# A change to a kernel

A Trainium2 kernel in raw Bass. Each change is traced through the code before it is run; then its result is given, and at the end why.

## The inputs

From the reference program:

~~~python
D_MODEL = 1024
BATCH = 1
SEQ = 256
DEPTH = 2
N_META = 16
D_ATTN = D_MODEL // 2
D_RNN = D_MODEL - D_ATTN
N_HEADS = 8
QK_NOPE = 64
QK_ROPE = 32
QK_HEAD = QK_NOPE + QK_ROPE
V_HEAD = D_ATTN // N_HEADS
Q_LORA = 384
KV_LORA = 256
ROPE_BASE = 10000.0
N_RNN_BLOCKS = 8
RNN_BLOCK = D_RNN // N_RNN_BLOCKS
CONV_W = 4
LRU_C = 8.0
D_FF = 2816
N_EXPERTS = 8
TOP_K = 2
D_FF_EXPERT = 1408
Q_BLOCK = 128
EPS = 1e-6
N_DENSE = (DEPTH + 1) // 2
N_MOE = DEPTH // 2
SPLITS = (Q_LORA, Q_LORA + KV_LORA, Q_LORA + KV_LORA + QK_ROPE, Q_LORA + KV_LORA + QK_ROPE + D_RNN)
D_IN = Q_LORA + KV_LORA + QK_ROPE + 2 * D_RNN
kernel_name = "hymba_mla_rglru_moe_trunk"
~~~

The reference program's inputs, by name, type and shape:

~~~text
x: float32 [1, 256, 1024]
positions: int32 [1, 256]
meta_tokens: float32 [16, 1024]
norm_mix_g: float32 [2, 1024]
w_in: float32 [2, 1024, 1696]
q_norm_g: float32 [2, 384]
w_uq: float32 [2, 384, 768]
kv_norm_g: float32 [2, 256]
w_ukv: float32 [2, 256, 1024]
q_head_g: float32 [2, 96]
k_head_g: float32 [2, 96]
conv_w: float32 [2, 4, 512]
conv_b: float32 [2, 512]
w_a: float32 [2, 8, 64, 64]
b_a: float32 [2, 512]
w_i: float32 [2, 8, 64, 64]
b_i: float32 [2, 512]
lru_lambda: float32 [2, 512]
attn_out_g: float32 [2, 512]
rnn_out_g: float32 [2, 512]
w_out: float32 [2, 1024, 1024]
norm_ffn_g: float32 [2, 1024]
ffn_w_gate: float32 [1, 1024, 2816]
ffn_w_up: float32 [1, 1024, 2816]
ffn_w_down: float32 [1, 2816, 1024]
router_w: float32 [1, 1024, 8]
moe_w_gate: float32 [1, 8, 1024, 1408]
moe_w_up: float32 [1, 8, 1024, 1408]
moe_w_down: float32 [1, 8, 1408, 1024]
~~~

## The kernel

This version passes the check below. Parts that the changes do not touch are left out, as marked.

~~~python
import concourse.bass as bass
from concourse import mybir
from concourse.alu_op_type import AluOpType as ALU
from contextlib import ExitStack, contextmanager
import numpy as np
F32 = mybir.dt.float32
F32R = mybir.dt.float32r
I32 = mybir.dt.int32
U32 = mybir.dt.uint32
ACT = mybir.ActivationFunctionType
AX = mybir.AxisListType
P = 128
# ... lines 13 to 16 left out
DEPTH = 2
DH2 = D // 2
CH = DH2 // P
NH, NOPE, ROPE = 8, 64, 32
# ... lines 21 to 23 left out
QC, KVC = QL // P, KVL // P
D_IN = QL + KVL + ROPE + 2 * DH2
CONV = 4
FF = 2816
FC = FF // P
NE, FE = 8, 1408
# ... lines 30 to 34 left out
SPL = 4
# ... lines 36 to 51 left out
C_LAST = C_TOK + 2
# ... lines 53 to 102 left out
class Block:
    def __init__(self, bank, order, before, per_order=0, per_before=0):
        self.bank, self.order, self.before = bank, order, before
        self.per_order, self.per_before = per_order, per_before
    def ready(self, i=0):
        return self.order + 1 + self.per_order * i
    def emptied(self, i=0):
        return self.before + self.per_before * i
class Plan:
    def __init__(self):
        self.order, self.before, self.blocks, self.turn = 0, [0] * 8, {}, 0
    def add(self, name, bank=None):
        if bank is None:
            bank, self.turn = self.turn % 4, self.turn + 1
        self.blocks[name] = Block(bank, self.order, self.before[bank])
        self.order += 1
        self.before[bank] += 1
    def loop(self, name, banks, times):
        per = [banks.count(b) for b in range(8)]
        for j, b in enumerate(banks):
# ... lines 123 to 128 left out
        self.eng, self.sem, self.base, self.n = eng, sem, 0, 0
# ... lines 130 to 144 left out
XR0 = QL + KVL + ROPE
W_IN_COLS = [(0, QL), (QL, KVL + ROPE), (XR0, GC), (XR0 + GC, GC), (XR0 + DH2, GC), (XR0 + DH2 + GC, GC)]
CHUNK_OF_IN = [0, 1, 2, 3, 6, 7]
UQ, UKV, WO = 4, 5, 8
W_IN_PIECES = [(0, m * P, P) for m in range(QC)] + [(1, 0, P), (1, P, P), (1, KVL + ROPE - QKH, QKH)]
W_IN_PIECES += [(j, m * P, P) for j in range(2, 6) for m in range(2)]
IN_BLOCKS = [("q", c) for c in range(QC)] + [("kv", 0), ("kv", 1), ("kr", 0)]
IN_BLOCKS += [("xr", c) for c in range(CH)] + [("gt", c) for c in range(CH)]
NB = len(IN_BLOCKS)
N_IN = NB - QC + PARTS
ATTENTION = [[("gt", 1), ("scores", 0), ("scores", 1), ("scores", 2), ("gt", 2), ("gt", 3), ("meta", 0),
              ("values", 0), ("values", 1), ("values", 2)],
             [("gt", 1), ("scores", 1), ("scores", 2), ("gt", 2), ("gt", 3), ("values", 1), ("values", 2)]]
OUT_BANK = (7, 4, 5)
VAR_AT = 8
AHEAD = 2
WARM = 5
P_BANK = (6, 7, 2)
GT_BANK = ((6, 5, 4, 7), (6, 5, 4, 5))
N_FF = 2 * (FF // GC) + KD
MIX0 = [0, PER_MIX + N_FF]
# ... lines 166 to 171 stand in the diff
        def add(*name, bank=None):
            pl.add((l, *name), bank)
        for k, (n, c) in enumerate(IN_BLOCKS[:NB - CH]):
            add(n, c, bank={("kv", 1): 6, ("kr", 0): 7}.get((n, c)))
            if k == QC - 1:
                add("n1part", bank=4)
            if k == QC:
                add("n1ss", bank=4)
            if (n, c) == ("xr", 1):
                add("latss", bank=4)
            if (n, c) == ("xr", 3):
# ... lines 183 to 197 stand in the diff
        for j in range(2):
            add("kn", j)
        add("v", 0, bank=6)
        for j in range(2, NH // 2):
            add("kn", j)
        add("qkss", bank=4)
        add("v", 1, bank=5)
        add("v", 2, bank=7)
# ... lines 206 to 208 left out
        for what, t in ATTENTION[l]:
            if what == "scores":
                for h in range(NH if t else 1):
                    add("s", t, h, bank=None if t else 6)
            elif what == "gt":
                add("gt", t, bank=GT_BANK[l][t])
            elif what == "meta":
                add("p", t, META, bank=6)
            elif what == "values":
                if t:
                    for i, h in enumerate(items(t)):
# ... lines 220 to 234 left out
        if l == 0:
            for j, b in enumerate((0, 1, 2, 3)):
# ... lines 237 to 274 left out
def build(nc, ins, out):
    pl = plan_blocks()
    B = pl.blocks
    positions = ins["positions"]
    with ExitStack() as ctx:
        def sem(name):
            return ctx.enter_context(nc.semaphore(name))
        def sb(name, shape, dt=F32, to=ctx):
            return to.enter_context(nc.sbuf_tensor(name, shape, dt))
        ps = ctx.enter_context(nc.psum_tensor("ps", [P, 8, 512], F32))
# ... lines 285 to 290 left out
        u32 = sb("u32", [P, KD, T])
# ... lines 292 to 305 left out
        gdiag = sb("gdiag", [P, 2, CH, P])
        hba = sb("hba", [P, DEPTH * CH])
        hbi = sb("hbi", [P, DEPTH * CH])
# ... lines 309 to 320 left out
        xr = sb("xr", [P, CH, T + CONV - 1], to=mixer)
        gt = sb("gt", [P, CH, T], to=mixer)
        xc = sb("xc", [P, CH, T], to=mixer)
        ta = sb("ta", [P, CH, T], to=mixer)
        tb = sb("tb", [P, CH, T], to=mixer)
        kr = sb("kr", [P, 3, T], to=mixer)
        qT = sb("qT", [P, NH, T], to=mixer)
        kT = sb("kT", [P, NH, T], to=mixer)
        vt = sb("vt", [P, 3, DH2], to=mixer)
        other = ExitStack()
        ksq = sb("ksq", [P, NH, T], to=other)
# ... lines 332 to 390 left out
        filled = sem("filled")
        emptied = [sem(f"emptied{b}") for b in range(8)]
# ... lines 393 to 418 left out
        lat_done = sem("lat_done")
        krg_done = sem("krg_done")
        krsq_done = sem("krsq_done")
        xc_done = sem("xc_done")
        ti_done = sem("ti_done")
# ... lines 424 to 439 left out
        n2_filled = sem("n2_filled")
        n2_part = sem("n2_part")
        n2_root = sem("n2_root")
        n1_root = sem("n1_root")
        rn_power = sem("rn_power")
        qscale_done = sem("qscale_done")
        sc_done = sem("sc_done")
        exp_done = sem("exp_done")
# ... lines 448 to 453 stand in the diff
        sgff = sem("sgff")
        aff_done = sem("aff_done")
        ahi_done = sem("ahi_done")
        alo_done = sem("alo_done")
        angle = sem("angle")
        sine = sem("sine")
        splus = sem("splus")
        splus_e = sem("splus_e")
# ... lines 462 to 489 left out
        def col(name, l, k=0, rows=slice(0, P)):
            first, per = ROWS[name]
            n = first + l * per + k
            return vec[rows, n:n + 1]
        def fill(eng, b, i=0):
            if b.before or b.per_before:
                if isinstance(b.emptied(i), int) and b.emptied(i) == 0:
                    return
                eng.wait_ge(emptied[b.bank], b.emptied(i))
        def bank(b, rows=slice(0, P), cols=slice(0, T)):
            return ps[rows, b.bank, cols]
# ... lines 501 to 512 left out
        def later(k):
            return [PARTS + 3] if k == 0 else [k + SPL + 1] if k >= QC else []
# ... lines 515 to 552 left out
        def matmul3(pe, dst, w, xs, start, stop, swap=False):
# ... lines 554 to 564 left out
        def _(sp):
# ... lines 566 to 570 left out
            def mixer_loads(l):
                pieces = {0: 4, 1: 7, 2: 9, 3: 11, 6: 13, 7: 15, 8: 17, 9: 19, 10: 21, 11: 23}
                for j in range(PER_MIX):
# ... lines 574 to 601 left out
                    if j == 3:
                        if l:
                            sp.wait_ge(filled, B[0, "wi", CH - 1].ready())
# ... lines 605 to 634 left out
            def expert_loads(done):
                with sp.Fori(0, NE) as e:
                    for j in range(PER_EXPERT):
                        n = MOE0 + j
                        freed(n, need_lo=MOES0 + 2 * (j - RAW + 1) + EP * (e + done))
                        if j < 8:
                            hf, kind, kk = j // 4, j // 2 % 2, j % 2
# ... lines 642 to 659 left out
        def _(pool):
# ... lines 661 to 667 left out
            pool.tensor_scalar(hbi[:, :], vec[:, fi:fi + n], 0.5, None, ALU.mult).then_inc(hba_done, 1)
# ... lines 669 to 720 left out
            for l in range(DEPTH):
                pool.wait_ge(lat_done, 5 * l + 5)
# ... lines 723 to 747 left out
                if l == 0:
                    pool.wait_ge(filled, B[l, "p", 0, META].ready())
# ... lines 750 to 800 left out
        def _(act):
# ... lines 802 to 812 left out
            def split(s, land, src, i=0, chunks=0):
# ... lines 814 to 819 left out
                elif s >= SPL:
# ... lines 821 to 823 left out
                    else:
                        act.wait_ge(filled, piece_used(s - SPL) + 2 * chunks * i)
                act.activation(placed(whi, s, src), src, ACT.Copy).then_inc(hi_done, 1)
            def mix(l, *js):
                for j in js:
                    split(SPLIT0[l] + j, *mix_piece(l, j))
            def ff(c, i=0, chunks=0):
                split(FFS0 + c, *ff_piece(c), i, chunks)
            def take(b, dst, func=ACT.Copy, rows=slice(0, P), cols=slice(0, T), done=None, i=0, **kw):
                act.wait_ge(filled, b.ready(i))
                act.activation(dst, bank(b, rows, cols), func, **kw).then_inc(emptied[b.bank], 1)
            def chunk(phase, c, c0, split_it=True):
                act.wait_ge(h_done, KD * phase + c + 1)
                l, g = divmod(phase, 2)
                if split_it:
                    act.activation(uhi[:, c, c0:T], hT[:, c, c0:T], ACT.Copy,
                                   scale=col(("norm_mix_g", "norm_ffn_g")[g], l, c)).then_inc(uhi_done, 1)
                dst = u32 if split_it else qT
                act.activation(dst[:, c, c0:T], hT[:, c, c0:T], ACT.Square).then_inc(nsq_done, 1)
            def root_all(b, dst, n, done):
                act.wait_ge(filled, b.ready())
                act.activation(dst, bank(b), ACT.Sqrt, bias=eps[:, :], scale=1.0 / n).then_inc(emptied[b.bank], 1)
                act.wait_ge(emptied[b.bank], b.before + 1)
                mark().then_inc(done, 1)
            def root_rows(b, rows):
                act.wait_ge(filled, b.ready())
# ... lines 850 to 853 left out
            def first_high(c):
                act.wait_ge(x_in[c // 2], 16)
                act.activation(uhi[:, c, :], hT[:, c, :], ACT.Copy, scale=col("norm_mix_g", 0, c)).then_inc(uhi_done, 1)
            def first_squares(cs):
                for c in cs:
                    act.activation(u32[:, c, :], hT[:, c, :], ACT.Square).then_inc(nsq_done, 1)
            def tables():
                act.wait_ge(angle, 1)
                act.activation(sinT[:, :], rope[:, 2, :], ACT.Sin).then_inc(sine, 1)
                act.wait_ge(angle, 2)
                act.activation(cosT[:, :], rope[:, 3, :], ACT.Sin).then_inc(sine, 1)
                act.wait_ge(splus, 1)
                act.activation(spt[:, 1, :], spt[:, 0, :], ACT.Exp, scale=-1.0).then_inc(splus_e, 1)
# ... lines 867 to 870 left out
            def tokens_high(hf):
                for t in range(2):
                    b = B["ut", t, hf]
                    act.wait_ge(filled, b.ready())
                    v = slice(t * D + hf * 512, t * D + hf * 512 + 512)
                    act.activation(uhi[:, :, :].rearrange("p k t -> p (k t)")[:, v], ps[:, b.bank, :], ACT.Copy)                       .then_inc(tok_hi, 1)
            act.wait_ge(vec_in, 16)
            for m in range(PARTS):
                first_high(2 * m)
                first_high(2 * m + 1)
                mix(0, m)
            first_squares(range(KD))
            mix(0, PARTS, PARTS + 1, PARTS + 2)
            for l in range(DEPTH):
                c0 = first_token(l)
                if l:
                    mix(l, 0, 1)
                    chunk(2, KD - 2, 0)
                    chunk(2, KD - 1, 0)
                    mix(l, 2, 3, PARTS, PARTS + 1, PARTS + 2)
                take(B[l, "n1part"], rsb[:, :])
                root_all(B[l, "n1ss"], rsb[:, :], ROPE * D, n1_root)
                for k, (name, c) in enumerate(IN_BLOCKS[:NB - CH]):
                    if (name, c) == ("xr", 2):
                        root_rows(B[l, "latss"], 2 * ROPE)
                    if name == "xr" and c == 0:
                        act.wait_ge(cq_raw, 6 * l + 6)
                        act.activation(u32[:, 0:QC, :], cq[:, :, :], ACT.Square).then_inc(squares, 1)
                        act.activation(u32[:, QC:QC + KVC, :], ckv[:, :, :], ACT.Square).then_inc(squares, 1)
                        act.activation(kr[NOPE:QKH, 2, :], kr[NOPE:QKH, 0, :], ACT.Square).then_inc(krsq_done, 1)
                    mix(l, *later(k))
                    if (name, c) == ("xr", 2):
# ... lines 903 to 914 stand in the diff
                        act.wait_ge(filled, b.ready())
# ... lines 916 to 932 stand in the diff
                    for c in range(CH):
                        n = l * CH + c
                        act.activation(xr[:, c, 0:T], ta[:, c, :], ACT.Exp, bias=nsp4[:, n:n + 1], scale=nsp4[:, n:n + 1])
                    mark().then_inc(decay_done, 1)
                    act.wait_ge(decay_done, l + 1)
                def decay_tanh():
                    for c in range(CH):
                        n = l * CH + c
                        act.activation(ta[:, c, :], ta[:, c, :], ACT.Tanh, bias=sp4[:, n:n + 1], scale=sp4[:, n:n + 1])\
                           .then_inc(th_done, 1)
# ... lines 943 to 951 stand in the diff
                act.wait_ge(s_done, l + 1)
                act.activation(ta[:, :, :], ta[:, :, :], ACT.Sqrt, scale=0.25).then_inc(root_done, 1)
                for t in range(3):
                    value_block(t)
                b = B[l, "qrt"]
                act.wait_ge(filled, b.ready())
                for t in range(3):
                    n = TILES[t][1]
                    heads_at = ps[0:n, b.bank, P * t:P * t + P].rearrange("p (g i) -> p g i", i=ROPE)[:, :, 0:2]
                    q = act.activation(rt[0:n, t, :].rearrange("p (g i) -> p g i", i=2), heads_at, ACT.Copy, scale=QKH ** -0.5)
# ... lines 962 to 964 left out
                def gate_square(c):
                    act.wait_ge(gt_done, CH * l + c + 1)
                    act.activation(ta[:, c, :], gt[:, c, :], ACT.Square).then_inc(gsq_done, 1)
                def gate_tanh(c):
                    act.wait_ge(ginner, CH * l + c + 1)
                    act.activation(ta[:, c, :], ta[:, c, :], ACT.Tanh, scale=0.7978845608028654 * 0.044715).then_inc(gtanh, 1)
                def rnn_square(c):
                    act.wait_ge(rnn_done, CH * l + c + 1)
                    act.activation(ta[:, c, :], xc[:, c, :], ACT.Square).then_inc(squares, 1)
                def exponential(t, h):
                    lead, n = TILES[t]
                    keys = lead + n
                    act.activation(scores[t][0:n, h, 0:keys], scores[t][0:n, h, 0:keys], ACT.Exp,
                                   bias=small[0:n, t, 1, h:h + 1], accum_out=small[0:n, t, 2, h:h + 1]).then_inc(exp_done, 1)
                def turned(t, h):
                    b = B[l, "p", t, h]
                    act.wait_ge(filled, b.ready())
                    if h >= 3:
                        act.wait_ge(pv_done, SUMS0[l, t] + h - 2)
                    act.activation(pT[:, h % 3, 0:t * P], ps[:, b.bank, 0:t * P], ACT.Copy).then_inc(emptied[b.bank], 1)
                def out_high(t):
                    lead, n = TILES[t]
                    b = B[l, "ot", t]
                    act.wait_ge(filled, b.ready())
                    turns = ps[:, b.bank, :].rearrange("p (c n) -> p c n", n=P)[:, :, 0:n]
                    act.activation(mx[:, 0, :, lead:lead + n], turns, ACT.Copy).then_inc(mixhi, CH)
                def rn_high(c):
                    act.wait_ge(rnn_done, CH * l + c + 1)
                    act.activation(rnh[:, c, c0:T], xc[:, c, c0:T], ACT.Copy, scale=col("rnn_out_g", l, c)).then_inc(mixhi, 1)
                def exponentials(t, after=None):
                    act.wait_ge(sc_done, len(tiles(0)) * l + tiles(l).index(t) + 1)
# ... lines 996 to 1024 left out
                act.wait_ge(filled, b.ready())
# ... lines 1026 to 1075 left out
                if l == 0:
# ... lines 1077 to 1079 left out
                    act.activation(rsb[:, :], ps[:, 4, 0:T], ACT.Copy).then_inc(n2_part, 1)
                    act.wait_ge(n2_filled, 2)
                    act.activation(rsb[:, :], ps[:, 4, 0:T], ACT.Sqrt, bias=eps[:, :], scale=1.0 / (ROPE * D)).then_inc(n2_root, 1)
                    def tanh_gate(k):
                        act.wait_ge(gs_done, k)
                        act.activation(tff[:, :, :], gsf[:, :, :], ACT.Tanh, scale=0.5).then_inc(sgff, 1)
                    with act.Fori(0, 5) as i:
                        for g in range(2):
# ... lines 1088 to 1094 left out
                            act.activation(ahi[:, bass.ds(4 * i + 2 * g, 2), :], aff[:, :, :], ACT.Copy).then_inc(ahi_done, 1)
# ... lines 1096 to 1101 left out
                    act.activation(ahi[:, 20:22, :], aff[:, :, :], ACT.Copy).then_inc(ahi_done, 1)
# ... lines 1103 to 1111 left out
            def experts(p):
                e0 = NE * p
                base = [XB[b] * NE * p for b in range(2)]
                def tokens(low, i):
                    for b in range(4):
                        act.wait_ge(xg_full, 8 * PAIRS * p + 4 * low + b + 1 + 8 * i)
                        act.activation((xel if low else xeh)[:, 2 * b:2 * b + 2, :, :],
                                       ps[:, b, :].rearrange("p (k h n) -> p k h n", k=2, h=2), ACT.Copy).then_inc(xg_free, 1)
                def result(e, side, early=False):
# ... lines 1121 to 1124 left out
                    act.activation(ysb[:, side, :], ps[:, 4:6, :].rearrange("p b n -> p (b n)"), ACT.Copy,
                                   scale=slotg[:, side, 0:1]).then_inc(y_done, 1)
                def expert(e, half, gathers, more, first=False):
                    n0 = [base[bk] + XB[bk] * e for bk in range(2)]
                    used = W0 + EP * (e + e0)
                    def sigmoid(hf, width):
                        act.wait_ge(w_used, used + 8 * hf + 4)
                        act.wait_ge(slot_done, e + e0 + 1)
                        act.activation(sg[:, 0:2 * width].rearrange("p (b n) -> p b n", b=2), ps[:, 0:2, 0:width],
                                       ACT.Tanh, scale=slotg[:, half, 1:2]).then_inc(sg_done, 1)
                    def turned(k0, bks):
                        for bk, cnt, blk in bks:
                            act.wait_ge(xr_full[bk], n0[bk] + blk)
                            act.activation(heh[:, k0:k0 + cnt, :], ps[:, 6 + bk, 0:cnt * P].rearrange("p (k n) -> p k n", k=cnt),
                                           ACT.Copy).then_inc(xr_hi[bk], 1)
# ... lines 1140 to 1178 left out
                for hf in range(2):
# ... lines 1180 to 1184 left out
                    act.activation(ysb[:, 1, v], ps[:, 4 + hf, :], ACT.Copy, scale=slotg[:, 1, 0:1])                       .then_inc(y_done if hf else half_done, 1)
# ... lines 1186 to 1194 left out
        def _(dve):
            ch = Chain(dve, d_link)
            link = ch.link
            dve.memset(gdiag[:, :, :, :], 0.0).then_inc(zeroed, 1)
# ... lines 1199 to 1212 left out
            def mix(l, *js):
                for j in js:
                    lo(SPLIT0[l] + j, *mix_piece(l, j))
# ... lines 1216 to 1224 left out
            def low_chunk(phase, c, c0):
                l, g = divmod(phase, 2)
                dve.wait_ge(uhi_done, KD * phase + c + 1)
                dve.scalar_tensor_tensor(ulo[:, c, c0:T], hT[:, c, c0:T], col(("norm_mix_g", "norm_ffn_g")[g], l, c),
                                         uhi[:, c, c0:T].bitcast(F32), ALU.mult, ALU.subtract).then_inc(ulo_done, 1)
            dve.wait_ge(vec_in, 16)
            for m in range(PARTS):
                low_chunk(0, 2 * m, 0)
                low_chunk(0, 2 * m + 1, 0)
                mix(0, m)
            for m in range(PARTS):
                dve.wait_ge(x_in[m], 16)
            dve.engine_nop().then_inc(h_done, KD)
            mix(0, PARTS, PARTS + 1, PARTS + 2)
            for l in range(DEPTH):
                c0 = first_token(l)
                if l:
                    mix(l, 2, 3, PARTS, PARTS + 1, PARTS + 2)
# ... lines 1243 to 1245 left out
                def scaled(name, c):
                    b = B[l, name, c]
                    r = slice(NOPE, QKH) if name == "kr" else slice(0, P)
                    dst = {"q": cq[:, c % QC, :], "kv": ckv[:, c % KVC, :], "kr": kr[r, 0, :], "xr": xr[:, c, CONV - 1:],
                           "gt": gt[:, c, :]}[name]
                    dve.wait_ge(filled, b.ready())
                    dve.tensor_tensor(dst, bank(b, r), rsb[r, :], ALU.mult).then_inc(emptied[b.bank], 1)
                    dve.wait_ge(emptied[b.bank], b.before + 1)
                def convolution(c):
                    cw = [vec[:, ROWS["conv_w"][0] + (l * CONV + j) * CH + c:][:, 0:1] for j in range(CONV)]
                    link(dve.tensor_scalar(xc[:, c, :], xr[:, c, 0:T], cw[0], col("conv_b", l, c), ALU.mult, ALU.add))
                    for j in range(1, CONV):
                        q = dve.scalar_tensor_tensor(xc[:, c, :], xr[:, c, j:j + T], cw[j], xc[:, c, :], ALU.mult, ALU.add)
                        if j < CONV - 1:
                            link(q)
                    q.then_inc(xc_done, 1)
                for k, (name, c) in enumerate(IN_BLOCKS[:NB - CH]):
                    if (name, c) == ("xr", 0):
                        link(dve.memset(xr[:, :, 0:CONV - 1], 0.0))
                    scaled(name, c)
                    if name != "xr":
                        dve.engine_nop().then_inc(cq_raw, 1)
                    if (name, c) == ("xr", CH - 1):
                        for bc, lat, g, cs in (("cqbc", cq, "q_norm_g", QC), ("kvbc", ckv, "kv_norm_g", KVC)):
                            b = B[l, bc]
                            dve.wait_ge(filled, b.ready())
                            for m in range(cs):
# ... lines 1273 to 1285 stand in the diff
                def gelu_gate(c):
                    scaled("gt", c)
                    dve.engine_nop().then_inc(gt_done, 1)
                gelu_gate(0)
                mix(l, *(j for k in range(NB - SPL - CH + 1, NB - CH - 1) for j in later(k)))
                dve.wait_ge(ti_done, l + 1)
                dve.wait_ge(xc_done, CH * (l + 1))
                link(dve.scalar_tensor_tensor(tb[:, :, :], tb[:, :, :], 1.0, xc[:, :, :], ALU.add, ALU.mult))
                decay = xr[:, :, 0:T]
# ... lines 1295 to 1298 left out
                dve.wait_ge(filled, b.ready())
                dve.wait_ge(krsq_done, l + 1)
                if not l:
                    dve.wait_ge(sine, 2)
# ... lines 1303 to 1306 left out
                for j in range(2):
                    b = B[l, "rot", j]
                    dve.wait_ge(filled, b.ready())
                    dve.tensor_tensor(ksq[:, 6 + j, :], bank(b), sinT[:, :], ALU.mult).then_inc(emptied[b.bank], 1)
                    link(dve.tensor_tensor(ksq[:, 4 + j, :], ksq[:, 4 + j, :], cosT[:, :], ALU.mult))
                    for i in range(4):
                        g = slice(ROPE * i, ROPE * (i + 1))
                        q = dve.tensor_tensor(qT[r, 4 * j + i, :], ksq[g, 6 + j, :], ksq[g, 4 + j, :], ALU.add)
                    if j == 0:
# ... lines 1316 to 1321 stand in the diff
                dve.tensor_tensor(tb[:, :, :], tb[:, :, :], ta[:, :, :], ALU.mult).then_inc(b_done, 1)
                n = slice(0, NOPE)
                for h in range(0, NH, 2):
                    b, b1 = B[l, "kbc", h], B[l, "kbc", h + 1]
                    assert b1.bank == b.bank + 1
                    dve.wait_ge(filled, b1.ready())
                    if h == 0:
                        dve.wait_ge(ksq_done, l + 1)
                        dve.wait_ge(vec_done, 1)
                    two = slice(b.bank, b.bank + 2)
                    dve.scalar_tensor_tensor(kT[n, h:h + 2, :], kT[n, h:h + 2, :], gqk[n, l:l + 1], ps[n, two, 0:T],
                                             ALU.mult, ALU.mult)
                    both = kr[r, 1:2, :].to_broadcast([ROPE, 2, T])
                    dve.tensor_tensor(kT[r, h:h + 2, :], both, ps[r, two, 0:T], ALU.mult).then_inc(emptied[b1.bank], 1)
                    dve.engine_nop().then_inc(emptied[b.bank], 1)
                dve.wait_ge(b_done, l + 1)
                def scan(*cs):
                    for c in cs:
                        dve.tensor_tensor_scan(xc[:, c, :], decay[:, c, :], tb[:, c, :], 0.0, ALU.mult, ALU.add)
                gelu_gate(1)
                dve.wait_ge(qscale_done, l + 1)
                def meta_maxima():
# ... lines 1344 to 1350 left out
                    dve.wait_ge(filled, b.ready())
# ... lines 1352 to 1356 left out
                def maxima(t):
# ... lines 1358 to 1362 left out
                    for h in range(NH):
                        b = B[l, "s", t, h]
                        dve.wait_ge(filled, b.ready())
                        q = dve.tensor_tensor_reduce(out=scores[t][0:n, h, 0:keys], in0=ps[0:n, b.bank, 0:keys],
                                                     in1=con[0:n, m0:m0 + keys], scale=rt[0:n, t, h:h + 1],
# ... lines 1368 to 1374 left out
                def turned(t, h):
                    b = B[l, "p", t, h]
                    cols = t * P if h < META else TILES[t][1]
                    dve.wait_ge(filled, b.ready())
# ... lines 1379 to 1381 left out
                def averages(t):
                    n = TILES[t][1]
                    o = osb_of(t)
                    dve.wait_ge(exp_done, NH * (len(tiles(0)) * l + tiles(l).index(t) + 1))
# ... lines 1386 to 1389 left out
                    dve.wait_ge(filled, b.ready())
# ... lines 1391 to 1407 left out
                def out_low(t):
                    lead, n = TILES[t]
                    b = B[l, "ot", t]
                    dve.wait_ge(filled, b.ready())
# ... lines 1412 to 1422 left out
                def group_sums():
                    b = B[l, "rnpart"]
                    dve.wait_ge(filled, b.ready())
                    dve.tensor_copy(tb[:, 0, c0:T], bank(b, cols=slice(c0, T))).then_inc(emptied[b.bank], 1)
                def rn_variance():
                    b = B[l, "rnvar"]
                    dve.wait_ge(filled, b.ready())
# ... lines 1430 to 1437 left out
                def gelu_times(c):
                    dve.wait_ge(gtanh, CH * l + c + 1)
                    link(dve.scalar_tensor_tensor(ta[:, c, :], ta[:, c, :], 1.0, gt[:, c, :], ALU.add, ALU.mult))
                    dve.scalar_tensor_tensor(xc[:, c, :], ta[:, c, :], 0.5, xc[:, c, :], ALU.mult, ALU.mult).then_inc(rnn_done, 1)
# ... lines 1442 to 1489 left out
                dve.engine_nop().then_inc(mixlo, 1)
# ... lines 1491 to 1495 left out
                def tokens_low(t, hf):
# ... lines 1497 to 1501 left out
                    if t:
                        dve.engine_nop().then_inc(tok_lo, 1)
                b = B[l, "rnbc"]
                dve.wait_ge(emptied[b.bank], b.before + 1)
                for m in range(KD):
                    b = B[l, "wo", m]
                    dve.wait_ge(filled, b.ready())
# ... lines 1509 to 1527 left out
                if l == 0:
# ... lines 1529 to 1531 left out
                    def group(banks, k, gate_at, m, lows):
# ... lines 1533 to 1536 left out
                        dve.engine_nop().then_inc(gs_done, 1)
# ... lines 1538 to 1546 left out
                        dve.engine_nop().then_inc(aff_done, 1)
# ... lines 1548 to 1551 left out
                    dve.engine_nop().then_inc(alo_done, 1)
# ... lines 1553 to 1562 left out
                    for m in range(KD):
                        i, q = divmod(m, 4)
                        b = B["dn", q]
                        dve.wait_ge(filled, b.ready(i))
                        link(dve.tensor_tensor(gsf[:, m % 2, :], bank(b), rsb[:, :], ALU.mult))
                        dve.engine_nop().then_inc(emptied[b.bank], 1)
# ... lines 1569 to 1587 left out
            dve.wait_ge(filled, b.ready())
# ... lines 1589 to 1603 left out
            last = con[:, C_LAST:C_LAST + 2].rearrange("p (t o) -> p t o", o=1).to_broadcast([P, 2, NE])
# ... lines 1605 to 1607 left out
            dve.wait_ge(filled, b.ready())
            link(dve.tensor_tensor(pos[:, :, 0:NE], ps[:, b.bank, 0:2 * NE].rearrange("p (t e) -> p t e", t=2),
                                   wtok[:, :, :], ALU.add))
            dve.engine_nop().then_inc(emptied[b.bank], 1)
            hot(0, 0)
            b = B[1, "n2ss"]
            dve.wait_ge(filled, b.ready())
            dve.tensor_scalar(rv[:, 3:5], ps[:, b.bank, 0:2], 1.0 / D, EPS, ALU.mult, ALU.add).then_inc(var_done, 1)
            dve.engine_nop().then_inc(emptied[b.bank], 1)
            tokens_low(1, 1)
            dve.engine_nop().then_inc(hact_done, 1)
            dve.engine_nop().then_inc(gate_read, 1)
# ... lines 1620 to 1626 left out
            def shares():
# ... lines 1628 to 1643 left out
                for j in range(2):
                    scale = rtmp[:, 4, 2 * j:2 * j + 2].rearrange("p (t o) -> p t o", o=1).to_broadcast([P, 2, NE])
# ... lines 1646 to 1654 left out
                for bk in range(2):
                    dve.engine_nop().then_inc(xr_free[bk], 1)
            def experts(p):
# ... lines 1658 to 1660 left out
                def slots(e, side, full):
# ... lines 1662 to 1672 left out
                    dve.engine_nop().then_inc(xr_free[0], 1)
# ... lines 1674 to 1740 left out
        def _(pe):
# ... lines 1742 to 1774 left out
            for l in range(DEPTH):
                c0 = first_token(l)
                def query_latents():
                    for part in range(PARTS):
                        s = SPLIT0[l] + part
                        chunk_ready(s)
                        for c in range(QC):
# ... lines 1782 to 1784 left out
                            for k in range(2):
# ... lines 1786 to 1790 left out
                                q = matmul3(pe, bank(b), w, normed_in(kk, slice(0, T)), kk == 0, kk == KD - 1)
# ... lines 1792 to 1795 left out
                def w_in_block(k):
                    name, c = IN_BLOCKS[k]
                    b = B[l, name, c]
                    fill(pe, b)
                    dense_block(b, SPLIT0[l] + PARTS - QC + k, range(KD), W_IN_PIECES[k][2], 0, normed_in).then_inc(filled, 1)
                query_latents()
                for k, (name, c) in enumerate(IN_BLOCKS[:NB - CH]):
                    if k >= QC:
                        w_in_block(k)
                    if k == QC - 1:
                        b = B[l, "n1part"]
                        fill(pe, b)
                        pe.wait_ge(nsq_done, 2 * KD * l + KD)
                        total_by_groups(b.bank, u32).then_inc(filled, 1)
                    if k == QC:
                        b = B[l, "n1ss"]
                        fill(pe, b)
                        total(b.bank).then_inc(filled, 1)
                    if (name, c) == ("xr", 1):
                        b = B[l, "latss"]
                        fill(pe, b)
                        pe.wait_ge(squares, (2 + CH) * l + 2)
                        pe.wait_ge(con_in, 16)
                        for c in range(QC + KVC):
                            k, second = divmod(c, 2)
                            n, at = (KVC, C_LATK) if second else (QC, C_LATQ)
                            q = pe.matmul(ps[ROPE * second:ROPE * (second + 1), b.bank, 0:T], con[:, at:at + ROPE],
                                          u32[:, QC * second + k, :], start=(k == 0), stop=(k == n - 1), skip_group_check=True)
                        q.then_inc(filled, 1)
                    if (name, c) == ("xr", CH - 1):
                        pe.wait_ge(rows_done, ROWS_DONE[l, "lat"])
                        for row, bc in enumerate(("cqbc", "kvbc")):
                            b = B[l, bc]
                            fill(pe, b)
                            spread(b.bank, ROPE * row).then_inc(filled, 1)
                def gate_half(c, half):
                    k = NB - CH + c
                    b = B[l, "gt", c]
                    ks = range(half * KD // 2, (half + 1) * KD // 2)
                    if half == 0:
                        fill(pe, b)
                    q = dense_block(b, SPLIT0[l] + PARTS - QC + k, ks, W_IN_PIECES[k][2], 0, normed_in, start=half == 0, stop=half == 1)
                    if half:
                        q.then_inc(filled, 1)
                w_in_block(NB - CH)
# ... lines 1841 to 1847 stand in the diff
                        for i, h in enumerate(heads):
                            c = h * QKH + at
                            q = pe.matmul(bank(b, slice(width * i, width * (i + 1))), wq[:, k, c:c + width], cq[:, k, :],
                                          start=(k == 0), stop=(k == QC - 1), skip_group_check=True)
                    q.then_inc(filled, 1)
# ... lines 1853 to 1869 stand in the diff
                pe.wait_ge(krg_done, l + 1)
                pe.matmul(bank(b, r), con[r, C_ROT + NOPE:C_ROT + QKH], kr[r, 1, :], start=True, stop=True).then_inc(filled, 1)
                for j in range(2):
                    b, raw_q = B[l, "rot", j], B[l, "qro", j]
                    fill(pe, b)
                    pe.wait_ge(emptied[raw_q.bank], raw_q.before + 1)
                    pe.matmul(bank(b), con[:, C_ROT:C_ROT + P], ksq[:, 4 + j, :], start=True, stop=True).then_inc(filled, 1)
                n = MIX0[l] + UKV
                wkv = raw[:, n % RAW, 0:KVC * NH * (NOPE + VH)].rearrange("p (k c) -> p k c", k=KVC)
                pe.wait_ge(landed[n % RAW], 16 * (n // RAW + 1))
                pe.wait_ge(lat_done, 5 * l + 5)
                def key_pairs(js):
                    for j in js:
                        b = B[l, "kn", j]
                        fill(pe, b)
                        for k in range(KVC):
                            for i in range(2):
                                at = (2 * j + i) * (NOPE + VH)
                                q = pe.matmul(bank(b, slice(NOPE * i, NOPE * (i + 1))), wkv[:, k, at:at + NOPE], ckv[:, k, :],
                                              start=(k == 0), stop=(k == KVC - 1), skip_group_check=True)
                        q.then_inc(filled, 1)
                def value_block(t):
                    lead, m = TILES[t]
                    b = B[l, "v", t]
                    fill(pe, b)
                    if t == 0:
                        pe.wait_ge(spread_done, l + 1)
                    for k in range(KVC):
                        wv = wkv[:, k, :].rearrange("p (h d) -> p h d", h=NH)[:, :, NOPE:]
# ... lines 1899 to 1906 left out
                fill(pe, b)
                pe.wait_ge(krsq_done, l + 1)
                for part in (0, 1, 3, 2):
                    if part == 2:
                        pe.wait_ge(ksq_done, l + 1)
                    for g in range(NH // 2):
                        w, sq = ((con[:, C_PAIR + 2:C_PAIR + 2 + ROPE], u32[:, g, :]),
                                 (con[:, C_QR + g % 2 * 4:C_QR + g % 2 * 4 + ROPE], u32[:, 4 + g // 2, :]),
                                 (con[:, C_PAIR:C_PAIR + ROPE], ksq[:, g, :]),
                                 (con[r, C_KR:C_KR + ROPE], kr[r, 2, :]))[part]
                        q = pe.matmul(ps[ROPE * g:ROPE * (g + 1), b.bank, 0:T], w, sq, start=(part == 0), stop=(part == 2),
# ... lines 1918 to 1927 left out
                for h in range(NH):
                    b = B[l, "kbc", h]
                    fill(pe, b)
                    spread(b.bank, h // 2 * ROPE + 2 + h % 2, QKH).then_inc(filled, 1)
# ... lines 1932 to 2011 left out
                def out_turned(t):
# ... lines 2013 to 2015 left out
                    pe.wait_ge(on_done, len(tiles(0)) * l + tiles(l).index(t) + 1)
# ... lines 2017 to 2084 left out
                else:
                    def group(banks, s, per, i, emp):
# ... lines 2087 to 2089 left out
                        for m, ks in steps:
# ... lines 2091 to 2103 left out
                            if not per and m == 0:
                                pe.wait_ge(emptied[4], B["ff", 0].before)
                                pe.wait_ge(nsq_done, 2 * KD)
                                total_by_groups(4, u32).then_inc(n2_filled, 1)
# ... lines 2108 to 2174 left out
            def experts(p):
# ... lines 2176 to 2193 left out
                def expert(e, half, pair, gathers, first=False):
# ... lines 2195 to 2198 left out
                    def hidden(hf, kind, width, js):
                        for c in js:
                            sl = weights(8 * hf + 4 * kind + c)
                            if c == 0:
                                pe.wait_ge((gate_read, hact_done)[kind], 2 * (e + e0) + hf + 1)
# ... lines 2204 to 2315 left out
~~~

## The check

Each version is built for the chip and then run in the instruction-level simulator with its race detector on. The run must end, and the outputs must be finite and agree with the reference within bounds. A version can fail by a data race, a semaphore race, a deadlock, NaN or inf, wrong values, a read of memory that it has not written, or a refusal by the build. The simulator fills memory that was never written with NaN and refuses most reads of bytes that still belong to an earlier tile.

## Change 1, to the kernel above

~~~diff
--- before.py
+++ after.py
@@ -166,6 +166,8 @@
 SPLIT0 = [0, MIX_SPLIT + 2 * N_FF]
 FF0, FFS0 = PER_MIX, MIX_SPLIT
 MOE0, MOES0 = MIX0[1] + PER_MIX, SPLIT0[1] + MIX_SPLIT
+FIRST_HEADS = [("gates", 0), ("gates", 1), ("qro", 0), ("qro", 1), ("gates", 2), ("qn", 0), ("gates", 3)] \
+    + [("qn", j) for j in range(1, NH // 2)]
 def plan_blocks():
     pl = Plan()
     for l in range(DEPTH):
@@ -183,15 +185,12 @@
                 add("cqbc", bank=4)
                 add("kvbc", bank=5)
                 add("gt", 0, bank=6)
-        for b in range(2):
-            add("qro", b)
-        for j in range(2):
-            add("qn", j)
-        for n in ("wa", "wi"):
-            for c in range(CH):
-                add(n, c)
-        for j in range(2, NH // 2):
-            add("qn", j)
+        for name, c in FIRST_HEADS:
+            if name == "gates":
+                add("wa", c)
+                add("wi", c)
+            else:
+                add(name, c)
         add("krr", bank=6)
         for b in range(2):
             add("rot", b, bank=4 + b)
@@ -448,6 +447,7 @@
         pv_done = sem("pv_done")
         on_done = sem("on_done")
         mixhi = sem("mixhi")
+        last_square = sem("last_square")
         mixlo = sem("mixlo")
         rnlo = sem("rnlo")
         gs_done = sem("gs_done")
@@ -903,12 +903,18 @@
                         if not l:
                             tables()
                         mark(ACT.Tanh)
-                def query_ropes():
-                    for j in range(2):
-                        b = B[l, "qro", j]
+                def query_ropes(j):
+                    b = B[l, "qro", j]
+                    act.wait_ge(filled, b.ready())
+                    act.activation(ksq[:, 4 + j, :], bank(b), ACT.Copy, scale=col("q_rope_g", l))
+                    act.activation(u32[:, 4 + j, :], bank(b), ACT.Square).then_inc(emptied[b.bank], 1)
+                def recurrence_gates(c):
+                    n = l * CH + c
+                    for name, dst, bias in (("wa", ta, hba), ("wi", tb, hbi)):
+                        b = B[l, name, c]
                         act.wait_ge(filled, b.ready())
-                        act.activation(ksq[:, 4 + j, :], bank(b), ACT.Copy, scale=col("q_rope_g", l))
-                        act.activation(u32[:, 4 + j, :], bank(b), ACT.Square).then_inc(emptied[b.bank], 1)
+                        act.activation(dst[:, c, :], bank(b), ACT.Tanh, bias=bias[:, n:n + 1], scale=0.5)\
+                           .then_inc(emptied[b.bank], 1)
                 def pairs(name, dst, sq, js):
                     for j in js:
                         b = B[l, name, j]
@@ -916,17 +922,18 @@
                         for i in range(2):
                             act.activation(dst[0:NOPE, 2 * j + i, :], bank(b, slice(NOPE * i, NOPE * (i + 1))), ACT.Copy)
                         act.activation(sq[:, j, :], bank(b), ACT.Square).then_inc(emptied[b.bank], 1)
-                query_ropes()
-                pairs("qn", qT, u32, range(2))
                 act.wait_ge(hba_done, 1)
-                for name, dst, bias in (("wa", ta, hba), ("wi", tb, hbi)):
-                    for c in range(CH):
-                        b = B[l, name, c]
-                        n = l * CH + c
-                        act.wait_ge(filled, b.ready())
-                        act.activation(dst[:, c, :], bank(b), ACT.Tanh, bias=bias[:, n:n + 1], scale=0.5)\
-                           .then_inc(emptied[b.bank], 1)
+                act.wait_ge(sine, 2)
+                last = FIRST_HEADS.index(("gates", CH - 1))
+                for what, j in FIRST_HEADS[:last + 1]:
+                    if what == "gates":
+                        recurrence_gates(j)
+                    elif what == "qro":
+                        query_ropes(j)
+                    else:
+                        pairs("qn", qT, u32, (j,))
                 mark().then_inc(ti_done, 1)
+                act.wait_ge(ti_done, l + 1)
                 act.wait_ge(vec_done, 1)
                 act.wait_ge(xc_done, CH * (l + 1))
                 def decay_exp():
@@ -943,9 +950,13 @@
                 def value_block(t):
                     take(B[l, "v", t], vt[:, t, :], cols=slice(0, DH2))
                 decay_exp()
-                pairs("qn", qT, u32, range(2, NH // 2))
+                pairs("qn", qT, u32, range(1, 3))
                 decay_tanh()
-                pairs("kn", kT, ksq, range(NH // 2))
+                pairs("qn", qT, u32, range(3, NH // 2))
+                pairs("kn", kT, ksq, range(NH // 2 - 1))
+                b = B[l, "kn", NH // 2 - 1]
+                act.wait_ge(filled, b.ready())
+                act.activation(ksq[:, NH // 2 - 1, :], bank(b), ACT.Square).then_inc(last_square, 1)
                 mark().then_inc(ksq_done, 1)
                 mark(ACT.Sqrt)
                 root_rows(B[l, "qkss"], P)
@@ -1273,13 +1284,16 @@
                                 dve.scalar_tensor_tensor(lat[:, m, :], lat[:, m, :], col(g, l, m), bank(b), ALU.mult,
                                                          ALU.mult).then_inc(lat_done, 1)
                             dve.engine_nop().then_inc(emptied[b.bank], 1)
-                    if k < NB - SPL - CH + 1:
+                    if name != "xr":
                         mix(l, *later(k))
                     if (name, c) == ("xr", 0):
                         convolution(0)
                     if (name, c) == ("xr", 1):
+                        mix(l, *later(k - 1))
                         rows(l, "lat", 2 * ROPE)
-                for c in range(1, CH):
+                    if (name, c) == ("xr", 2):
+                        convolution(1)
+                for c in range(2, CH):
                     convolution(c)
                 r = slice(NOPE, QKH)
                 dve.tensor_scalar(kr[r, 1, :], kr[r, 0, :], col("k_head_g", l, 0, r), None, ALU.mult).then_inc(krg_done, 1)
@@ -1316,6 +1330,12 @@
                         dve.wait_ge(th_done, CH * (l + 1))
                         dve.scalar_tensor_tensor(ta[:, :, :], square, 1.0, ta[:, :, :], ALU.add, ALU.mult).then_inc(s_done, 1)
                 q.then_inc(qrot_done, 1)
+                b = B[l, "kn", NH // 2 - 1]
+                dve.wait_ge(filled, b.ready())
+                for i in range(2):
+                    dve.tensor_copy(kT[0:NOPE, NH - 2 + i, :], bank(b, slice(NOPE * i, NOPE * (i + 1))))
+                dve.wait_ge(last_square, l + 1)
+                dve.engine_nop().then_inc(emptied[b.bank], 1)
                 mix(l, *later(NB - CH - 1))
                 rows(l, "qk", P)
                 dve.wait_ge(root_done, l + 1)
@@ -1841,7 +1861,6 @@
                 n = MIX0[l] + UQ
                 wq = raw[:, n % RAW, 0:QC * NH * QKH].rearrange("p (k c) -> p k c", k=QC)
                 pe.wait_ge(landed[n % RAW], 16 * (n // RAW + 1))
-                pe.wait_ge(lat_done, 5 * l + 3)
                 def query_block(b, heads, at, width):
                     fill(pe, b)
                     for k in range(QC):
@@ -1853,17 +1872,20 @@
                 def query_pairs(js):
                     for j in js:
                         query_block(B[l, "qn", j], (2 * j, 2 * j + 1), 0, NOPE)
-                for j in range(2):
-                    query_block(B[l, "qro", j], range(4 * j, 4 * j + 4), NOPE, ROPE)
-                query_pairs(range(2))
                 pe.wait_ge(gdiag_in, 64 * (l + 1))
-                for kind, name in enumerate(("wa", "wi")):
-                    for c in range(CH):
-                        b = B[l, name, c]
-                        fill(pe, b)
-                        pe.wait_ge(xc_done, CH * l + c + 1)
-                        pe.matmul(bank(b), gdiag[:, kind, c, :], xc[:, c, :], start=True, stop=True).then_inc(filled, 1)
-                query_pairs(range(2, NH // 2))
+                for what, j in FIRST_HEADS:
+                    if what == "gates":
+                        pe.wait_ge(xc_done, CH * l + j + 1)
+                        for kind, name in enumerate(("wa", "wi")):
+                            b = B[l, name, j]
+                            fill(pe, b)
+                            pe.matmul(bank(b), gdiag[:, kind, j, :], xc[:, j, :], start=True, stop=True).then_inc(filled, 1)
+                    elif what == "qro":
+                        if j == 0:
+                            pe.wait_ge(lat_done, 5 * l + 3)
+                        query_block(B[l, "qro", j], range(4 * j, 4 * j + 4), NOPE, ROPE)
+                    else:
+                        query_pairs((j,))
                 r = slice(NOPE, QKH)
                 b = B[l, "krr"]
                 fill(pe, b)
~~~

### Trace

1. The hunks, in order.
 - `FIRST_HEADS` is gates 0, gates 1, qro 0, qro 1, gates 2, qn 0, gates 3, qn 1..3. The plan adds blocks in that order.
 - A new semaphore `last_square` is made.
 - ACT: `query_ropes(j)` and `recurrence_gates(c)` run per item, with new waits on `sine` and `ti_done`.
 - ACT: qn 1, 2 come after `decay_exp`, and qn 3 after `decay_tanh`. For kn 3 ACT only writes `ksq[:, 3, :]`.
 - DVE: split piece 11 moves from xr 0 to xr 1, and `convolution(1)` moves up to xr 2.
 - DVE: it copies kn 3 into `kT` heads 6 and 7 and releases the bank.
 - PE: the order follows `FIRST_HEADS`, and the `lat_done` wait moves to qro 0.

2. Does PE fill in plan order? `filled` is one counter with `ready() = order + 1`. After `w_in_block(NB - CH)` (gt 0), PE walks `FIRST_HEADS`, filling wa j then wi j. The plan adds wa then wi too. krr follows both. The old list had 2+2+8+2 = 14 blocks and the new one has 8+2+4 = 14, so `turn` leaves this part unchanged.

3. Banks: q0, q1, q2, kv0, xr0..3 take eight turns, so layer 0 starts at bank 0. wa0:0, wi0:1, wa1:2, wi1:3, qro0:0, qro1:1, wa2:2, wi2:3, qn0:0, wa3:1, wi3:2, qn1:3, qn2:0, qn3:1, kn0:2, kn1:3, kn2:0, kn3:1. ACT drains in the same order as the fills, so no fill waits for a block drained after the one it feeds. For qn3, PE needs wa3 drained. ACT does that before `ti_done`.

4. Which waits went from PE? `lat_done >= 5l+3`, at the old place, and the second `xc_done` wait of each gate pair, a repeat. Gates read `gdiag` (`gdiag_in` is still waited) and `xc[:, j]` (`xc_done >= 4l+j+1`). The first reader of `cq` is qro 0, where `if j == 0: pe.wait_ge(lat_done, 5 * l + 3)` stands. qn 0 comes later in the list, so it is covered as well. In layer 1 SP waits for `B[0, "wi", CH - 1].ready()` before the diagonal blocks are reloaded, and wi 3 is still the last gate block.

5. Split pieces on DVE: `later(k)` gives 7 for k=0 and k+5 for k>=3. `name != "xr"` covers k=0..5, so 7, 8, 9, 10. At xr 1 (k=7) `later(6)` gives 11. After gt 0, `range(7, 9)` gives 12 and 13. `later(9)` gives 14. Every piece occurs once and in order. PE needs 11 only for gt 0, after xr 3, and xr 1..3 use pieces 8, 9, 10, finished by k=5. ACT has made the high part of 11 at its own k=6. No circle forms.

6. Convolutions: `convolution(1)` at xr 2 reads `xr[:, 1, :]`, written by `scaled("xr", 1)`, which waits on its own `emptied` count, and the linked memset of the first three columns. The order of `xc_done` increments remains 0, 1, 2, 3. `rows(l, "lat", ...)` still comes after xr 1.

7. ACT reads its own `ta` in `decay_exp`. Its last write is gates 3. `mark().then_inc(ti_done, 1)` and `act.wait_ge(ti_done, l + 1)` order that. `xr` is overwritten only after `xc_done >= 4(l+1)`. `sine` reaches 2 from `tables()` earlier on the same queue in layer 0 and never falls, so that wait cannot hang.

8. Is `u32` ready for the qkss matmuls, whose parts 0 and 1 wait only for `krsq_done`? qn0's square precedes its `emptied[0]`, waited by qn2. qn1's is waited by kn1 (bank 3), qn2's by kn2 (bank 0), qn3's by kn3 (bank 1). `u32[:, 4+j]` is covered by the rot wait on `raw_q.before + 1`. `ksq[:, 3]` precedes the `ksq_done` mark. All are ordered.

9. Could ACT, PE and DVE circle at kn 3? DVE reaches its wait after rot and `th_done`. ACT gives `th_done` in `decay_tanh`, before qn 3. PE's kn 3 needs qn 3 drained by ACT, and ACT's path from there to kn 3 waits only for `filled`. PE also waits for `spread_done` at value block 0, before kn 3. Its increment is in omitted lines, so its place against the new DVE wait cannot be read. The Pool block that waits for `lat_done >= 5l+5` is omitted too.

10. Release of bank 1: DVE copies, waits `last_square >= l+1`, then its `engine_nop` increments `emptied[1]` once. ACT no longer increments it for kn 3, so the total stays one. PE filled kn 3 only after the qn 3 increment, so the two increments are ordered. The nop follows the copies on DVE's in-order queue, and `engine_nop` reaches the engine.

11. `kT` heads 6 and 7 now come from DVE: 64 partitions from start 0 or 64, fp32, one PSUM input, which is legal. The next reader is the DVE multiply at h=6. The Trainium skill's Vector engine page warns that the DRAIN does not make a same-engine read after write safe. Here the nop after the copies raises a semaphore, `rows(l, "qk", P)` follows, the kbc fills come after that, and DVE's multiply waits for them on `filled`. The body of `rows` and the PE wait before kbc are omitted, but the kbc spread uses those rows. ACT's kT writes for heads 0..5 still precede `ksq_done`.

12. Does anything order ACT's square of kn 3 against DVE's copies of the same bank? No: both wait only for `filled` at the same value, and `last_square` is waited after the copies. Both accesses are reads, so no byte can change between them. The skill's PSUM page says that two engines reading one bank and quadrant together raise a collision on the chip, so this is a hardware hazard. Whether the simulator's detector counts two reads is not settled by the printed lines. ACT handles qn 3 and kn 0..2 first and DVE has rotations first, so an overlap in time is possible but not certain.

13. Weighing: order counts, piece coverage, bank counts and reads after writes close. The riskiest new access is the double read of bank 1. Its release is closed by `dve.wait_ge(last_square, l + 1)` before the nop. If a failure comes, the likely one is a bank conflict there, and next a circle through the unseen `spread_done`. The forecast is a pass, with that reservation.

Verdict before the run: it passes the check (chance of passing: 66 in 100).

### Result

The version failed with a data race.

~~~text
PsumBankConflict: PSUM bank conflict (core 0): Activation READ(ps) and the earlier DVE READ(ps) both use PSUM bank 1, partitions 0-31, and nothing orders them: the earlier instruction is DVE instruction #98 and engine Activation is only synchronized with DVE instructions through #82.
Prior Instruction I-3284 : DVE TensorCopy wait:S[filled]>=38 out=[dt.float32@kT_set+1632:[[2176, 64], [1, 272]]] in=[dt.float32@ps_set+512:[[4096, 64], [1, 272]]] 
Current Instruction I-864 : ACT Activation wait:S[filled]>=38 out=[dt.float32@ksq_set+816:[[2176, 128], [1, 272]]] in=[dt.float32@ps_set+512:[[4096, 128], [1, 272]], 0, 1, 0] func=ActivationFunctionType.Square  update:S[last_square]++1
~~~

## Trying a fix

Step 12 found it. I-864 is ACT's square for `last_square` and I-3284 is DVE's copy into `kT`; both read bank 1 after the same `filled` >= 38, the `ready()` of kn 3. ACT knows DVE only through #82, not #98. Moving the `last_square` wait before the copies orders them.

~~~diff
--- before.py
+++ after.py
@@ -1333,7 +1333,7 @@
                 b = B[l, "kn", NH // 2 - 1]
                 dve.wait_ge(filled, b.ready())
+                dve.wait_ge(last_square, l + 1)
                 for i in range(2):
                     dve.tensor_copy(kT[0:NOPE, NH - 2 + i, :], bank(b, slice(NOPE * i, NOPE * (i + 1))))
-                dve.wait_ge(last_square, l + 1)
                 dve.engine_nop().then_inc(emptied[b.bank], 1)
                 mix(l, *later(NB - CH - 1))
~~~

The square raises `last_square` on completion, so both copies follow its read, and the nop still releases bank 1 once. ACT's path to that square waits only for `filled`, and PE had to reach kn 3 for DVE's old wait too, so no new circle forms. No count or bank changes. The remaining risk is a second fault: the copies carry no link before the kbc multiply, although the fill of kbc 3 waits for bank 1, likely the same bank. Chance of passing: 83 in 100.

The patched version passed the check.

The run confirms that ordering the two reads clears the message with no circle; the patched version was not run on a chip. The patch cures the fault and gives up only the overlap of square and copies. "ACT's path to that square waits only for `filled`" holds from qn 3 on; before it stands `act.wait_ge(xc_done, CH * (l + 1))`. The bank of kbc 3 was a guess at left-out lines.

## Why change 1 failed

The deciding rule is on the Trainium skill's PSUM page: two engines may not access one bank and quadrant together, reads against reads included. Before the change ACT alone drained `kn` 3, through `pairs("kn", kT, ksq, range(NH // 2))`. On trn2 overlapping reads raise `PSUM_COLLISION` and mostly return wrong data, so a run on the chip would go wrong whenever the two overlap. Whether they do in this kernel was not run.

The trace in hindsight. Step 12 had the cause: "both wait only for `filled` at the same value, and `last_square` is waited after the copies". It then set the finding aside because the detector's treatment of two reads was "not settled" and an overlap was "possible but not certain". The printed lines indeed do not say how the detector treats two reads, but neither ground supports a pass. The PSUM page counts reads against reads as a collision, and the message shows that the check asks for an ordering between the accesses.

Step 13 named the double read as the riskiest access and rightly called its release closed by `dve.wait_ge(last_square, l + 1)` before the nop, but that line orders only the release. Its false step was to forecast a pass with the reads still unordered.

The banks of step 3 and the piece numbers of step 5 recount correctly. The circle through `spread_done` suspected in step 9 did not appear: the patched version keeps that order and passes.

To carry over. When a change lets two of PE, ACT and DVE access one PSUM bank, check that the accesses themselves are ordered on every shared quadrant, reads against reads included; a wait placed after an engine's access orders only what follows the wait, such as the release.
